# A change to a kernel

A Trainium2 kernel in Tile for eight cores. Each change is traced through the code before it is run; then its result is given, and at the end why.

## The reference

~~~python
import math
import jax, jax.numpy as jnp
from jax import lax
import numpy as np
D_MODEL = 1024
BATCH = 1
SEQ = 512
DEPTH = 2
N_MIXERS = 2
SSM_GROUP = 16
SSM_GROUPS = D_MODEL // SSM_GROUP
SSM_STATE = 64
CONV_WIDTH = 3
FFN_HIDDEN = ((8 * D_MODEL + 3 * 256 - 1) // (3 * 256)) * 256
N_SSM_LAYERS = (DEPTH + 1) // 2
N_CONV_LAYERS = DEPTH // 2
RMS_EPS = 1e-6
DT_MIN = 1e-3
DT_MAX = 1e-1
kernel_name = "hybrid_s5_shortconv_adaln"
def rms_norm(x, g):
    x32 = x.astype(jnp.float32)
    y = x32 * lax.rsqrt(jnp.mean(x32 * x32, axis=-1, keepdims=True) + RMS_EPS)
    return (y * g.astype(jnp.float32)).astype(x.dtype)
def modulate(h, shift, scale):
    return h * (1.0 + scale) + shift
def _ssm_combine(e1, e2):
    a1r, a1i, b1r, b1i = e1
    a2r, a2i, b2r, b2i = e2
    ar = a2r * a1r - a2i * a1i
    ai = a2r * a1i + a2i * a1r
    br = a2r * b1r - a2i * b1i + b2r
    bi = a2r * b1i + a2i * b1r + b2i
    return (ar, ai, br, bi)
def s5_mixer(h, a_re, a_im, log_step, b_re, b_im, c_re, c_im, d, w_out):
    bsz, seqlen, _ = h.shape
    f32 = jnp.float32
    u = h.astype(f32).reshape(bsz, seqlen, SSM_GROUPS, SSM_GROUP)
    lr = jnp.minimum(a_re.astype(f32), -1e-4)
    li = a_im.astype(f32)
    dt = jnp.exp(log_step.astype(f32))[:, None]
    mag = jnp.exp(lr * dt)
    abr = mag * jnp.cos(li * dt)
    abi = mag * jnp.sin(li * dt)
    den = lr * lr + li * li
    qr = ((abr - 1.0) * lr + abi * li) / den
    qi = (abi * lr - (abr - 1.0) * li) / den
    br, bim = b_re.astype(f32), b_im.astype(f32)
    bbar_re = qr[..., None] * br - qi[..., None] * bim
    bbar_im = qr[..., None] * bim + qi[..., None] * br
    bu_re = jnp.einsum('blgh,gph->blgp', u, bbar_re)
    bu_im = jnp.einsum('blgh,gph->blgp', u, bbar_im)
    a_r = jnp.broadcast_to(abr[None, None], (1, seqlen, SSM_GROUPS, SSM_STATE))
    a_i = jnp.broadcast_to(abi[None, None], (1, seqlen, SSM_GROUPS, SSM_STATE))
    _, _, xr, xi = lax.associative_scan(_ssm_combine, (a_r, a_i, bu_re, bu_im), axis=1)
    y = (jnp.einsum('ghp,blgp->blgh', c_re.astype(f32), xr)
         - jnp.einsum('ghp,blgp->blgh', c_im.astype(f32), xi))
    y = y.reshape(bsz, seqlen, D_MODEL) + d.astype(f32) * h.astype(f32)
    y = jax.nn.gelu(y).astype(h.dtype)
    val, gate = jnp.split(y @ w_out, 2, axis=-1)
    return val * jax.nn.sigmoid(gate)
def short_conv_mixer(h, w_in, conv_w, w_out):
    bg, cg, v = jnp.split(h @ w_in, 3, axis=-1)
    cv = cg * v
    conv = lax.conv_general_dilated(
        cv, conv_w[:, None, :].astype(cv.dtype), window_strides=(1,),
        padding=[(CONV_WIDTH - 1, 0)], dimension_numbers=('NWC', 'WIO', 'NWC'),
        feature_group_count=D_MODEL)
    return (bg * conv) @ w_out
def swiglu(h, w_in, w_out):
    g, u = jnp.split(h @ w_in, 2, axis=-1)
    return (jax.nn.silu(g) * u) @ w_out
def setup_float32(seed: int = 0) -> dict:
    key = jax.random.key(0)
    ks = jax.random.split(key, 24)
    D, G, P, H, F = D_MODEL, SSM_GROUPS, SSM_STATE, SSM_GROUP, FFN_HIDDEN
    nrm = jax.random.normal
    x = nrm(ks[0], (BATCH, SEQ, D), jnp.float32)
    c = nrm(ks[1], (BATCH, D), jnp.float32)
    norm1_g = 1.0 + 0.02 * nrm(ks[2], (DEPTH, D), jnp.float32)
    norm2_g = 1.0 + 0.02 * nrm(ks[3], (DEPTH, D), jnp.float32)
    w_ada = 0.5 * D ** -0.5 * nrm(ks[4], (DEPTH, D, 6 * D), jnp.float32)
    b_ada = 0.01 * nrm(ks[5], (DEPTH, 6 * D), jnp.float32)
    n_idx = jnp.arange(P, dtype=jnp.float32)
    ssm_a_re = -0.5 + 0.01 * nrm(ks[6], (N_SSM_LAYERS, G, P), jnp.float32)
    ssm_a_im = math.pi * n_idx + 0.01 * nrm(ks[7], (N_SSM_LAYERS, G, P), jnp.float32)
    ssm_log_step = jax.random.uniform(ks[8], (N_SSM_LAYERS, G), jnp.float32,
                                      math.log(DT_MIN), math.log(DT_MAX))
    ssm_b_re = (2 * H) ** -0.5 * nrm(ks[9], (N_SSM_LAYERS, G, P, H), jnp.float32)
    ssm_b_im = (2 * H) ** -0.5 * nrm(ks[10], (N_SSM_LAYERS, G, P, H), jnp.float32)
    ssm_c_re = (2 * P) ** -0.5 * nrm(ks[11], (N_SSM_LAYERS, G, H, P), jnp.float32)
    ssm_c_im = (2 * P) ** -0.5 * nrm(ks[12], (N_SSM_LAYERS, G, H, P), jnp.float32)
    ssm_d = nrm(ks[13], (N_SSM_LAYERS, D), jnp.float32)
    ssm_w_out = D ** -0.5 * nrm(ks[14], (N_SSM_LAYERS, D, 2 * D), jnp.float32)
    conv_w_in = D ** -0.5 * nrm(ks[15], (N_CONV_LAYERS, D, 3 * D), jnp.float32)
    conv_w = CONV_WIDTH ** -0.5 * nrm(ks[16], (N_CONV_LAYERS, CONV_WIDTH, D), jnp.float32)
    conv_w_out = D ** -0.5 * nrm(ks[17], (N_CONV_LAYERS, D, D), jnp.float32)
    w_ffn_in = D ** -0.5 * nrm(ks[18], (DEPTH, D, 2 * F), jnp.float32)
    w_ffn_out = F ** -0.5 * nrm(ks[19], (DEPTH, F, D), jnp.float32)
    final_g = 1.0 + 0.02 * nrm(ks[20], (D,), jnp.float32)
    return {"x": x, "c": c, "norm1_g": norm1_g, "norm2_g": norm2_g,
            "w_ada": w_ada, "b_ada": b_ada,
            "ssm_a_re": ssm_a_re, "ssm_a_im": ssm_a_im, "ssm_log_step": ssm_log_step,
            "ssm_b_re": ssm_b_re, "ssm_b_im": ssm_b_im,
            "ssm_c_re": ssm_c_re, "ssm_c_im": ssm_c_im,
            "ssm_d": ssm_d, "ssm_w_out": ssm_w_out,
            "conv_w_in": conv_w_in, "conv_w": conv_w, "conv_w_out": conv_w_out,
            "w_ffn_in": w_ffn_in, "w_ffn_out": w_ffn_out, "final_g": final_g}
def reference_float32(x, c, norm1_g, norm2_g, w_ada, b_ada,
              ssm_a_re, ssm_a_im, ssm_log_step, ssm_b_re, ssm_b_im,
              ssm_c_re, ssm_c_im, ssm_d, ssm_w_out,
              conv_w_in, conv_w, conv_w_out,
              w_ffn_in, w_ffn_out, final_g):
    c_act = jax.nn.silu(c)
    for i in range(DEPTH):
        mods = c_act @ w_ada[i] + b_ada[i]
        sh1, sc1, g1, sh2, sc2, g2 = [m[:, None, :] for m in jnp.split(mods, 6, axis=-1)]
        h = modulate(rms_norm(x, norm1_g[i]), sh1, sc1)
        j = i // N_MIXERS
        if i % N_MIXERS == 0:
            mix = s5_mixer(h, ssm_a_re[j], ssm_a_im[j], ssm_log_step[j],
                           ssm_b_re[j], ssm_b_im[j], ssm_c_re[j], ssm_c_im[j],
                           ssm_d[j], ssm_w_out[j])
        else:
            mix = short_conv_mixer(h, conv_w_in[j], conv_w[j], conv_w_out[j])
        x = x + g1 * mix
        h = modulate(rms_norm(x, norm2_g[i]), sh2, sc2)
        x = x + g2 * swiglu(h, w_ffn_in[i], w_ffn_out[i])
    return rms_norm(x, final_g)
_drawn_inputs = setup_float32
def setup_float32(seed=0):
    import zlib
    import numpy as np
    out = dict(_drawn_inputs(seed))
    spreads = {}
    factors = {'norm1_g': 4.748,
     'norm2_g': 6.627,
     'b_ada': 3.072,
     'ssm_a_re': 64.0,
     'ssm_a_im': 51.432,
     'ssm_log_step': 58.864,
     'ssm_b_re': 64.0,
     'ssm_b_im': 64.0,
     'ssm_c_re': 64.0,
     'ssm_c_im': 64.0,
     'final_g': 8.783}
    for name, (base, spread) in spreads.items():
        noise = np.random.default_rng([zlib.crc32(name.encode()), seed]).standard_normal(out[name].shape)
        drawn = base * np.exp(spread * noise) if base else spread * noise
        out[name] = __import__('jax').numpy.asarray(drawn.astype(out[name].dtype))
    for name, factor in factors.items():
        out[name] = (out[name] * factor).astype(out[name].dtype)
    return out
def setup_inputs():
    return {k: jnp.asarray(v).astype(jnp.bfloat16) for k, v in setup_float32(0).items()}
def reference(**inputs):
    out = reference_float32(**{k: v.astype(jnp.float32) for k, v in inputs.items()})
    return jax.tree.map(lambda v: v.astype(jnp.bfloat16), out)
~~~

## The kernel

This version passes the check below. Parts that the changes do not touch are left out, as marked.

~~~python
from contextlib import ExitStack
import concourse.bass as bass
from concourse import mybir
F32 = mybir.dt.float32
BF16 = mybir.dt.bfloat16
AF = mybir.ActivationFunctionType
ALU = mybir.AluOpType
D = 1024
L = 512
H = 2
TH = L // H
FS = 352
FT = (128, 128, 96)
T = 8
NC = L // T
CH = NC // H
MAGIC = 12582912.0
TWO_PI = 6.283185307179586
C1 = 6.28125
C2 = 0.0019350051879882812
C3 = TWO_PI - C1 - C2
EPS = 1e-6
def input_shard_spec():
    c = ("core_a", "core_b", "hbm")
    return {
# ... lines 26 to 40 left out
def kernel(tc, ins, outs):
    nc = tc.nc
    out = outs[0]
    v, s, g, te, sy = nc.vector, nc.scalar, nc.gpsimd, nc.tensor, nc.sync
    pid = sy.partition_id()
# ... lines 46 to 52 left out
    ):
        ep_cm = tc.sbuf_pool(name="early", bufs=1)
        ep = ep_cm.__enter__()
        def psum(shape, dt=F32, name="ps"):
            return pp.tile(shape, dt, name=name, tag="ps")
        rowsA = cp.tile([33, 128], BF16, name="rowsA")
        rowsB = cp.tile([12, 128], BF16, name="rowsB")
        ls42 = cp.tile([4, 2], BF16, name="ls42")
        sy.dma_start(out=rowsA[0:8, :], in_=ins["c"].rearrange("o (k p) -> (o k) p", p=128))
        xt = ep.tile([128, 4, D], BF16, name="xt")
        xo = wp.tile([128, 4, 128], BF16, name="xo")
        xv = ins["x"][0].rearrange("(t p) d -> p t d", p=128)
        wada = wp.tile([128, 2, 6, 8, 128], BF16, name="wada")
        adav = ins["w_ada"].rearrange("l (k p) (m c) -> p l m k c", p=128, m=6)
        def load_ada(l, m):
            sy.dma_start(out=wada[:, l, m], in_=adav[:, l, m, :, bass.ds(own, 128)])
        for t in range(4):
            s.dma_start(out=xt[:, t], in_=xv[:, t])
        g.dma_start(out=ls42[:], in_=ins["ssm_log_step"][0].rearrange("(q e) -> q e", e=2))
        g.dma_start(out=rowsB[4:8, :], in_=ins["ssm_a_re"][0].rearrange("(q e) p -> q (e p)", e=2))
        g.dma_start(out=rowsB[8:12, :], in_=ins["ssm_a_im"][0].rearrange("(q e) p -> q (e p)", e=2))
        load_ada(0, 0)
        load_ada(0, 1)
        sy.dma_start(out=xo[:], in_=xv[:, :, bass.ds(own, 128)])
        sy.dma_start(
            out=rowsA[8:20, :],
            in_=ins["b_ada"].rearrange("l (m c) -> (l m) c", m=6)[:, bass.ds(own, 128)],
        )
        for i, (nm, n) in enumerate((("norm1_g", 2), ("norm2_g", 2))):
            g.dma_start(out=rowsA[20 + 2 * i : 22 + 2 * i, :], in_=ins[nm][:, :])
        g.dma_start(out=rowsA[24:25, :], in_=ins["ssm_d"][:, :])
        g.dma_start(out=rowsA[25:28, :], in_=ins["conv_w"][0])
        g.dma_start(out=rowsA[28:29, :], in_=ins["final_g"].rearrange("(o c) -> o c", o=1))
        Br = cp.tile([128, 4, 16], BF16, name="Br")
        Bi = cp.tile([128, 4, 16], BF16, name="Bi")
        Cin = ep.tile([128, 2, 2, 64], BF16, name="Cin")
        g.dma_start(out=Br[:], in_=ins["ssm_b_re"][0].rearrange("(q e) p h -> (e p) q h", e=2))
        g.dma_start(out=Bi[:], in_=ins["ssm_b_im"][0].rearrange("(q e) p h -> (e p) q h", e=2))
        for r, nm in enumerate(("ssm_c_re", "ssm_c_im")):
            cv_ = ins[nm][0].rearrange("g h p -> (g h) p")
            for e in range(2):
                g.dma_start(out=Cin[:, r, e, :], in_=cv_)
        for m in range(2, 6):
            load_ada(0, m)
        wglu = wp.tile([128, 8, 2, 128], BF16, name="wglu")
        gv = ins["ssm_w_out"][0].rearrange("(k p) (m c) -> p k m c", p=128, m=2)
        for m in range(2):
            sy.dma_start(out=wglu[:, :, m, :], in_=gv[:, :, m, bass.ds(own, 128)])
        wfi = [wp.tile([128, 8, 2, FS], BF16, name="wfi0"), None]
        wfo = [wp.tile([128, 8, 3, 128], BF16, name="wfo0"), None]
        wci = wp.tile([128, 8, 3, 128], BF16, name="wci")
        wco = wp.tile([128, 8, 128], BF16, name="wco")
        def load_ffn(l):
            fv = ins["w_ffn_in"][l].rearrange("(k p) (m c) -> p k m c", p=128, m=2)
            for m in range(2):
                sy.dma_start(out=wfi[l][:, :, m, :], in_=fv[:, :, m, bass.ds(pid * FS, FS)])
            for kt in range(3):
                r = FT[kt]
                ov = ins["w_ffn_out"][l].rearrange("(r f) c -> f r c", r=8)
                sy.dma_start(out=wfo[l][0:r, :, kt, :], in_=ov[kt * 128 : kt * 128 + r])
        load_ada(1, 0)
        load_ada(1, 1)
        load_ada(1, 3)
        load_ada(1, 4)
        load_ffn(0)
        cvv = ins["conv_w_in"][0].rearrange("(k p) (m c) -> p k m c", p=128, m=3)
        for m in range(3):
            sy.dma_start(out=wci[:, :, m, :], in_=cvv[:, :, m, bass.ds(own, 128)])
        load_ada(1, 2)
        sy.dma_start(out=wco[:], in_=ins["conv_w_out"][0].rearrange("(k p) c -> p k c", p=128))
        load_ada(1, 5)
        ident_f = cp.tile([128, 128], F32, name="ident_f")
        ident = cp.tile([128, 128], BF16, name="ident")
        ones_f = cp.tile([128, 128], F32, name="ones_f")
        ones_b = cp.tile([128, 1], BF16, name="ones_b")
        mhalf = cp.tile([128, 4], F32, name="mhalf")
        mult = cp.tile([128, 74], F32, name="mult")
        g.memset(ones_f[:], 1.0)
        g.memset(ones_b[:], 1.0)
        g.memset(mhalf[:], -0.5)
        g.affine_select(out=ident_f[:], in_=ones_f[:], pattern=[[1, 128]], compare_op=ALU.is_equal,
                        fill=0.0, base=0, channel_multiplier=-1)
        g.tensor_copy(out=ident[:], in_=ident_f[:])
        g.iota(mult[:, 0:9], pattern=[[1, 9]], base=0, channel_multiplier=0, allow_small_or_imprecise_dtypes=True)
        g.memset(mult[:, 9:10], 0.5)
        g.iota(mult[:, 10:74], pattern=[[8, 64]], base=0, channel_multiplier=0, allow_small_or_imprecise_dtypes=True)
        v.tensor_copy(out=rowsB[0:4, :].rearrange("q (e p) -> q e p", e=2),
                      in_=ls42[:].unsqueeze(2).to_broadcast([4, 2, 64]))
        psB = psum([128, 12], BF16)
        te.transpose(psB[:], rowsB[:], ident[0:12, 0:12])
        colB = cp.tile([128, 12], F32, name="colB")
        v.tensor_copy(out=colB[:], in_=psB[:])
        psA = psum([128, 29], BF16)
        te.transpose(psA[:, 0:8], rowsA[0:8, :], ident[0:8, 0:8])
        cact = cp.tile([128, 8], BF16, name="cact")
        dt = cp.tile([128, 4], F32, name="dt")
        s.activation(out=dt[:], in_=colB[:, 0:4], func=AF.Exp)
        s.activation(out=cact[:], in_=psA[:, 0:8], func=AF.Silu)
        psA2 = psum([128, 29], BF16)
        te.transpose(psA2[:], rowsA[0:29, :], ident[0:29, 0:29])
        colA = cp.tile([128, 29], F32, name="colA")
        v.tensor_copy(out=colA[:], in_=psA2[:])
        def t4(name):
            return cp.tile([128, 4], F32, name=name)
# ... lines 157 to 166 left out
        NM = 74
        ang = ep.tile([128, 2, 4, NM], F32, name="ang")
        rnd = ep.tile([128, 2, 4, NM], F32, name="rnd")
        trig = ep.tile([128, 2, 4, NM], F32, name="trig")
# ... lines 171 to 176 left out
        earg = cp.tile([128, 4, 9], F32, name="earg")
        v.tensor_tensor(out=earg[:], in0=mult[:, 0:9].unsqueeze(1).to_broadcast([128, 4, 9]),
                        in1=xx[:].unsqueeze(2).to_broadcast([128, 4, 9]), op=ALU.mult)
        mag = cp.tile([128, 4, 9], F32, name="mag")
# ... lines 181 to 184 left out
        A = cp.tile([128, 2, 4, 9], F32, name="A")
# ... lines 186 to 209 left out
        Bb = cp.tile([128, 2, 4, 16], F32, name="Bb")
        m1 = cp.tile([128, 4, 16], F32, name="m1")
        m2 = cp.tile([128, 4, 16], F32, name="m2")
# ... lines 213 to 218 left out
        BS = ep.tile([128, 2, 9, 4, 2, 16], BF16, name="BS")
        g.memset(BS[:].rearrange("p a b c d e -> p (a b c d e)"), 0.0)
        p1 = ep.tile([128, 8, 4, 16], F32, name="p1")
        p2 = ep.tile([128, 8, 4, 16], F32, name="p2")
        p3 = ep.tile([128, 8, 4, 16], F32, name="p3")
        p4 = ep.tile([128, 8, 4, 16], F32, name="p4")
        def bpow(a):
            return a[:, :, 0:8].rearrange("p q j -> p j q").unsqueeze(3).to_broadcast([128, 8, 4, 16])
        def bb(r):
            return Bb[:, r].unsqueeze(1).to_broadcast([128, 8, 4, 16])
        v.tensor_tensor(out=p1[:], in0=bb(0), in1=bpow(Are), op=ALU.mult)
# ... lines 230 to 236 left out
        BT = ep.tile([128, 2, 8, 128], BF16, name="BT")
# ... lines 238 to 243 left out
        CT = cp.tile([128, 2, 4, 16], F32, name="CT")
# ... lines 245 to 250 left out
        CC = ep.tile([128, 2, 9, 4, 2, 16], BF16, name="CC")
        g.memset(CC[:].rearrange("p a b c d e -> p (a b c d e)"), 0.0)
        def cpow(a):
            return a.rearrange("p q j -> p j q").unsqueeze(3).to_broadcast([128, 9, 4, 16])
        def cb(r):
            return CT[:, r].unsqueeze(1).to_broadcast([128, 9, 4, 16])
        c1, c2, c3, c4 = (ep.tile([128, 9, 4, 16], F32, name=f"cc{i}", tag=f"p{i + 1}") for i in range(4))
        nAre = cp.tile([128, 4, 9], F32, name="nAre")
# ... lines 259 to 267 left out
        KB = ep.tile([128, 8, 128], BF16, name="KB")
# ... lines 269 to 279 left out
        rho = ep.tile([128, 2, 4, NC], F32, name="rho")
# ... lines 281 to 285 left out
        mods = cp.tile([128, 12], F32, name="mods")
        def ada(l, m):
            i = l * 6 + m
            pm = psum([128, 1])
            for k in range(8):
                te.matmul(pm[:], lhsT=wada[:, l, m, k, :], rhs=cact[:, k : k + 1], start=(k == 0), stop=(k == 7))
            v.tensor_tensor(out=mods[:, i : i + 1], in0=pm[:], in1=colA[:, 8 + i : 9 + i], op=ALU.add)
        def mod(l, m):
            return mods[:, l * 6 + m : l * 6 + m + 1]
        def aff(dst, l, m, gcol):
            v.scalar_tensor_tensor(out=dst, in0=mod(l, m), scalar=1.0, in1=colA[:, gcol : gcol + 1],
                                   op0=ALU.add, op1=ALU.mult)
        ssq = cp.tile([128, 4], F32, name="ssq")
        junk = ep.tile([128, 2, D], BF16, name="junk")
# ... lines 300 to 307 left out
        a0 = cp.tile([128, 1], F32, name="a0")
        aff(a0[:], 0, 1, 20)
        rs0 = cp.tile([128, 4], F32, name="rs0")
        v.tensor_scalar(out=rs0[:], in0=ssq[:], scalar1=1.0 / D, scalar2=EPS, op0=ALU.mult, op1=ALU.add)
        g.tensor_tensor(out=rs0[:], in0=rs0[:], in1=mhalf[:], op=ALU.pow)
        xs = cp.tile([128, 4, 128], BF16, name="xs")
# ... lines 314 to 317 left out
        hT = ep.tile([128, T, NC], BF16, name="hT")
        v.tensor_scalar(out=hT[:], in0=px[:].rearrange("p a b -> p (a b)").rearrange("p (c t) -> p t c", t=T),
                        scalar1=a0[:], scalar2=mod(0, 0), op0=ALU.mult, op1=ALU.add)
        xr = [cp.tile([128, L], F32, name=f"xr{i}") for i in range(4)]
# ... lines 322 to 324 left out
        s.copy(out=xr[0][:], in_=px2[:].rearrange("p a b -> p (a b)"))
        FW = 128 + 2
        src, dst, names = {}, {}, []
        def xbuf(n, ss, ds_, dt, share=None, ssrc=None):
            names.append(n)
            src[n] = ssrc if ssrc is not None else xp.tile(ss, dt, name=f"s_{n}")
            dst[n] = dst[share] if share else xp.tile(ds_, dt, name=f"d_{n}")
        xbuf("md", [128, 3], [128, 8, 3], F32)
        for h in range(H):
# ... lines 334 to 340 left out
            xbuf(f"fin{h}", [128, FW], [128, 8, FW], F32)
        uniq = list({id(t): t for t in dst.values()}.values())
        with tc.collective(replica_groups=[list(range(8))], sems=len(names),
                           shared_outs=[t[:] for t in uniq]) as cc:
            sem = dict(zip(names, cc.sems))
            def send(n):
                inc = cc.remote_dma_broadcast_einops(dst[n][:], src[n][:], remote_sem=sem[n], repeat="R p f -> S p R f")
                cc.wait_inc(sem[n], inc, acquire=[dst[n][:]])
            Y = psum([128, T, NC])
            for j in range(T):
                te.matmul(Y[:, j:T, :], lhsT=KB[:, j, :], rhs=hT[:, 0 : T - j, :], start=(j == 0), stop=False,
                          skip_group_check=True)
            T1 = ep.tile([128, 2, 4, NC], F32, name="T1", tag="p1")
            T2 = ep.tile([128, 2, 4, NC], F32, name="T2", tag="p2")
            for q in range(4):
                qs = slice(32 * q, 32 * q + 32)
                Sq = psum([128, 2, NC])
                for r in range(2):
                    for t in range(T):
                        te.matmul(Sq[:, r, :], lhsT=BT[qs, r, T - 1 - t, :], rhs=hT[qs, t, :],
                                  start=(t == 0), stop=(t == T - 1))
                v.tensor_tensor(out=T1[:, :, q], in0=Sq[:], in1=cosT[:, q].unsqueeze(1).to_broadcast([128, 2, NC]), op=ALU.mult)
                v.tensor_tensor(out=T2[:, :, q], in0=Sq[:], in1=sinT[:, q].unsqueeze(1).to_broadcast([128, 2, NC]), op=ALU.mult)
            W = ep.tile([128, 2, 4, NC], F32, name="W", tag="p3")
            v.tensor_tensor(out=W[:, 0], in0=T1[:, 0], in1=T2[:, 1], op=ALU.add)
            v.tensor_tensor(out=W[:, 1], in0=T1[:, 1], in1=T2[:, 0], op=ALU.subtract)
            V = ep.tile([128, 2, 4, NC], F32, name="V", tag="p4")
            v.tensor_tensor_scan(out=V[:].rearrange("p a b c -> p (a b c)"), data0=rho[:].rearrange("p a b c -> p (a b c)"),
                                 data1=W[:].rearrange("p a b c -> p (a b c)"), initial=0.0, op0=ALU.mult, op1=ALU.add)
            U1 = ep.tile([128, 2, 4, NC], F32, name="U1", tag="p1")
            U2 = ep.tile([128, 2, 4, NC], F32, name="U2", tag="p2")
            v.tensor_tensor(out=U1[:], in0=V[:], in1=cosT.unsqueeze(1).to_broadcast([128, 2, 4, NC]), op=ALU.mult)
            g.tensor_tensor(out=U2[:], in0=V[:], in1=sinT.unsqueeze(1).to_broadcast([128, 2, 4, NC]), op=ALU.mult)
            X = ep.tile([128, 2, 4, NC + 1], BF16, name="X")
            g.memset(X[:, :, :, 0:1], 0.0)
            v.tensor_tensor(out=X[:, 0, :, 1:], in0=U1[:, 0], in1=U2[:, 1], op=ALU.subtract)
            v.tensor_tensor(out=X[:, 1, :, 1:], in0=U1[:, 1], in1=U2[:, 0], op=ALU.add)
            for h in range(H):
                for q in range(4):
                    qs = slice(32 * q, 32 * q + 32)
                    for t in range(T):
                        for r in range(2):
                            te.matmul(Y[qs, t, h * CH : (h + 1) * CH],
                                      lhsT=CC[:, r, t + 1, q].rearrange("p a b -> p (a b)"),
                                      rhs=X[:, r, q, h * CH : (h + 1) * CH], start=False,
                                      stop=True, skip_group_check=True)
            for h in range(H):
                s.activation(out=src[f"y{h}"][:].rearrange("p (c t) -> p t c", t=T), in_=Y[:, :, h * CH : (h + 1) * CH],
                             func=AF.Gelu_apprx_tanh)
                send(f"y{h}")
            ep_cm.__exit__(None, None, None)
            kp = stack.enter_context(tc.sbuf_pool(name="work", bufs=2, reuse_waits="tile"))
            wl = stack.enter_context(tc.sbuf_pool(name="late", bufs=1, reuse_waits="tile"))
            wfi[1] = wl.tile([128, 8, 2, FS], BF16, name="wfi1")
            wfo[1] = wl.tile([128, 8, 3, 128], BF16, name="wfo1")
            load_ffn(1)
            for m in range(2, 6):
                ada(0, m)
            for m in (0, 1, 3, 4, 2, 5):
                ada(1, m)
            norms = ((0, 4, 3, 22), (1, 1, 0, 21), (1, 4, 3, 23))
            for i, (l, ms, mb, gc) in enumerate(norms):
                v.tensor_copy(out=src["md"][:, i : i + 1], in_=mod(l, mb))
            send("md")
            g1h = cp.tile([128, 1], F32, name="g1h")
            v.tensor_scalar_mul(out=g1h[:], in0=mod(0, 2), scalar1=0.5)
            av = cp.tile([128, 3], F32, name="av")
            gav = cp.tile([128, 3], F32, name="gav")
# ... lines 409 to 412 left out
            xa_ = [cp.tile([128, L], F32, name=f"xa{i}") for i in range(2)]
            s.activation(out=xa_[0][:], in_=xr[0][:], func=AF.Copy, scale=av[:, 0:1])
            shb = cp.tile([128, 3, 8], BF16, name="shb")
            for i in range(3):
                v.tensor_copy(out=shb[:, i], in_=dst["md"][:, :, i])
            def bias_of(w, ni, cols, name):
                b = cp.tile([128, len(cols)], F32, name=name)
                pb = psum([128, len(cols)])
                v.memset(pb[:], 0.0)
                for i, (m, c0, cn) in enumerate(cols):
                    for k in range(8):
                        te.matmul(pb[0:cn, i : i + 1], lhsT=w[:, k, m, c0 : c0 + cn], rhs=shb[:, ni, k : k + 1],
                                  start=(k == 0), stop=(k == 7), skip_group_check=True)
                v.tensor_copy(out=b[:], in_=pb[:])
                return b
            fcols = [(m, 128 * i, FT[i]) for i in range(3) for m in range(2)]
            bf = [None, None]
            bf[0] = bias_of(wfi[0], 0, fcols, "bf0")
            def rms_rows(sname):
                rs = kp.tile([128, 2], F32, name="rs")
                v.reduce_sum(out=rs[:], in_=dst[sname][:].rearrange("p r t -> p t r"), axis=mybir.AxisListType.X)
                v.tensor_scalar(out=rs[:], in0=rs[:], scalar1=1.0 / D, scalar2=EPS, op0=ALU.mult, op1=ALU.add)
                g.tensor_tensor(out=rs[:], in0=rs[:], in1=mhalf[:, 0:2], op=ALU.pow)
                dg = kp.tile([128, 2, 128], F32, name="dg")
                v.tensor_tensor(out=dg[:], in0=ident_f[:].unsqueeze(1).to_broadcast([128, 2, 128]),
                                in1=rs[:].unsqueeze(2).to_broadcast([128, 2, 128]), op=ALU.mult)
                pr = psum([128, TH])
                te.matmul(pr[:], lhsT=ones_f[:], rhs=dg[:].rearrange("p a b -> p (a b)"), start=True, stop=True)
                rb = kp.tile([128, TH], F32, name="rb")
                s.copy(out=rb[:], in_=pr[:])
                return rb
            def mm8(w, xa, c0, cn, m):
                p = psum([128, TH])
                for k in range(8):
                    te.matmul(p[0:cn], lhsT=w[:, k, m, c0 : c0 + cn], rhs=xa[:, k, :], start=(k == 0), stop=(k == 7))
                return p
            def ffn_in(l, h, xname, sname, b):
                xa = dst[xname]
                rb = None
                for i in range(3):
                    n = FT[i]
                    pg = mm8(wfi[l], xa, 128 * i, n, 0)
                    pu = mm8(wfi[l], xa, 128 * i, n, 1)
                    if rb is None:
                        rb = rms_rows(sname)
                    an = f"a{l}{i}{h}"
                    tg = kp.tile([128, TH], F32, name="tg")
                    v.tensor_tensor(out=tg[0:n], in0=pg[0:n], in1=rb[0:n], op=ALU.mult)
                    sg = kp.tile([128, TH], F32, name="sg")
                    s.activation(out=sg[0:n], in_=tg[0:n], func=AF.Silu, bias=b[0:n, 2 * i : 2 * i + 1])
                    tu = kp.tile([128, TH], F32, name="tu")
                    v.tensor_tensor(out=tu[0:n], in0=pu[0:n], in1=rb[0:n], op=ALU.mult)
                    v.scalar_tensor_tensor(out=src[an][:], in0=tu[0:n], scalar=b[0:n, 2 * i + 1 : 2 * i + 2],
                                           in1=sg[0:n], op0=ALU.add, op1=ALU.mult)
                    send(an)
            def residual(i, pz, h):
                hs = slice(h * TH, (h + 1) * TH)
                xn, sn = f"x{i + 1}{h}", f"s{i + 1}{h}"
                xb = xa_[i % 2]
                v.scalar_tensor_tensor(out=src[xn][:], in0=pz, scalar=gav[:, i : i + 1], in1=xb[:, hs], op0=ALU.mult, op1=ALU.add)
                send(xn)
                v.scalar_tensor_tensor(out=xr[i + 1][:, hs], in0=pz, scalar=gates[i], in1=xr[i][:, hs], op0=ALU.mult, op1=ALU.add)
                sq = kp.tile([128, TH], BF16, name="sq")
                s.activation(out=sq[:], in_=xr[i + 1][:, hs], func=AF.Square)
                pst = psum([128, 2])
                for t in range(2):
                    te.matmul(pst[:, t : t + 1], lhsT=sq[:, t * 128 : t * 128 + 128], rhs=ones_b[:], start=True, stop=True)
                v.tensor_copy(out=src[sn][:], in_=pst[:])
                send(sn)
                if i < 2:
                    s.activation(out=xa_[(i + 1) % 2][:, hs], in_=xr[i + 1][:, hs], func=AF.Copy, scale=av[:, i + 1 : i + 2])
            for h in range(H):
                ya = dst[f"y{h}"]
                pg = mm8(wglu, ya, 0, 128, 1)
                pv = mm8(wglu, ya, 0, 128, 0)
                tg = kp.tile([128, TH], F32, name="tg")
                s.activation(out=tg[:], in_=pg[:], func=AF.Tanh, scale=0.5)
                mix = kp.tile([128, TH], F32, name="mix")
                v.scalar_tensor_tensor(out=mix[:], in0=tg[:], scalar=1.0, in1=pv[:], op0=ALU.add, op1=ALU.mult)
                residual(0, mix[:], h)
            for h in range(H):
                ffn_in(0, h, f"x1{h}", f"s1{h}", bf[0])
            for h in range(H):
                po = psum([128, TH])
                for i in range(3):
                    for r in range(8):
                        te.matmul(po[:], lhsT=wfo[0][0 : FT[i], r, i, :], rhs=dst[f"a0{i}{h}"][:, r, :],
                                  start=(i == 0 and r == 0), stop=(i == 2 and r == 7))
                residual(1, po[:], h)
            bc = bias_of(wci, 1, [(m, 0, 128) for m in range(3)], "bc")
            bf[1] = bias_of(wfi[1], 2, fcols, "bf1")
            dgw = cp.tile([128, 3, 128], BF16, name="dgw")
            for j in range(3):
                v.tensor_scalar_mul(out=dgw[:, j], in0=ident_f[:], scalar1=colA[:, 25 + j : 26 + j])
            cvb = cp.tile([128, L + 2], BF16, name="cvb")
            v.memset(cvb[:, 0:2], 0.0)
            tbs = []
            for h in range(H):
                xa = dst[f"x2{h}"]
                pcg = mm8(wci, xa, 0, 128, 1)
                pvv = mm8(wci, xa, 0, 128, 2)
                rb = rms_rows(f"s2{h}")
                pbg = mm8(wci, xa, 0, 128, 0)
                tcg = kp.tile([128, TH], F32, name="tg")
                v.tensor_tensor(out=tcg[:], in0=pcg[:], in1=rb[:], op=ALU.mult)
                scg = kp.tile([128, TH], F32, name="sg")
                s.activation(out=scg[:], in_=tcg[:], func=AF.Identity, bias=bc[:, 1:2])
                tv = kp.tile([128, TH], F32, name="tu")
                v.tensor_tensor(out=tv[:], in0=pvv[:], in1=rb[:], op=ALU.mult)
                v.scalar_tensor_tensor(out=cvb[:, 2 + h * TH : 2 + (h + 1) * TH], in0=tv[:], scalar=bc[:, 2:3],
                                       in1=scg[:], op0=ALU.add, op1=ALU.mult)
                tb = kp.tile([128, TH], F32, name="mix")
                v.tensor_tensor(out=tb[:], in0=pbg[:], in1=rb[:], op=ALU.mult)
                pcv = psum([128, TH])
                for j in range(3):
                    te.matmul(pcv[:], lhsT=dgw[:, j], rhs=cvb[:, h * TH + j : h * TH + j + TH], start=(j == 0), stop=(j == 2))
                v.scalar_tensor_tensor(out=src[f"cv{h}"][:], in0=tb[:], scalar=bc[:, 0:1], in1=pcv[:],
                                       op0=ALU.add, op1=ALU.mult)
                send(f"cv{h}")
            dgg = kp.tile([128, 2, 128], F32, name="dg")
            for j, col in enumerate((mod(1, 5), colA[:, 28:29])):
                v.tensor_scalar_mul(out=dgg[:, j], in0=ident_f[:], scalar1=col)
            pgr = psum([128, 256])
            te.matmul(pgr[:], lhsT=ones_f[:], rhs=dgg[:].rearrange("p a b -> p (a b)"), start=True, stop=True)
            grow = cp.tile([128, 2, 128], F32, name="grow")
            s.copy(out=grow[:].rearrange("p a b -> p (a b)"), in_=pgr[:])
            for i in range(3):
                n = FT[i]
                v.tensor_tensor(out=wfo[1][0:n, :, i, :], in0=wfo[1][0:n, :, i, :],
                                in1=grow[0:n, 0].unsqueeze(1).to_broadcast([n, 8, 128]), op=ALU.mult)
            for h in range(H):
                ca = dst[f"cv{h}"]
                po = psum([128, TH])
                for k in range(8):
                    te.matmul(po[:], lhsT=wco[:, k], rhs=ca[:, k, :], start=(k == 0), stop=(k == 7))
                residual(2, po[:], h)
            for h in range(H):
                ffn_in(1, h, f"x3{h}", f"s3{h}", bf[1])
            for h in range(H):
                po = psum([128, 2, 128])
                for t in range(2):
                    ts = slice(h * TH + t * 128, h * TH + t * 128 + 128)
                    te.matmul(po[:, t], lhsT=xr[3][:, ts], rhs=ident_f[:], start=True, stop=False, skip_group_check=True)
                    for i in range(3):
                        for r in range(8):
                            te.matmul(po[:, t], lhsT=dst[f"a1{i}{h}"][:, r, t * 128 : t * 128 + 128],
                                      rhs=wfo[1][0 : FT[i], r, i, :], start=False, stop=(i == 2 and r == 7),
                                      skip_group_check=True)
                fs = src[f"fin{h}"]
                q4 = kp.tile([128, 128], BF16, name="q4")
                for t in range(2):
                    s.activation(out=q4[:], in_=po[:, t], func=AF.Square, accum_out=fs[:, 128 + t : 129 + t])
                v.tensor_tensor(out=fs[:, 0:128].bitcast(BF16).rearrange("p (a b) -> p a b", a=2), in0=po[:],
                                in1=grow[:, 1].unsqueeze(1).to_broadcast([128, 2, 128]), op=ALU.mult)
                send(f"fin{h}")
            for h in range(H):
                fd = dst[f"fin{h}"]
                tot = kp.tile([128, 2], F32, name="tot")
                v.reduce_sum(out=tot[:], in_=fd[:, :, 128:130].rearrange("p r t -> p t r"),
# ... lines 572 to 574 left out
                for t in range(2):
                    ot = kp.tile([128, 8, 128], BF16, name="ot")
                    zin = fd[:, :, t * 64 : t * 64 + 64].bitcast(BF16)
                    r0 = h * TH + t * 128
                    ov = out[0, r0 : r0 + 128, :]
                    if t == 0:
                        v.tensor_scalar_mul(out=ot[:], in0=zin, scalar1=tot[:, t : t + 1])
                        sy.dma_start(out=ov, in_=ot[:].rearrange("p a b -> p (a b)"))
                    else:
                        s.activation(out=ot[:], in_=zin, func=AF.Copy, scale=tot[:, t : t + 1])
                        s.dma_start(out=ov, in_=ot[:].rearrange("p a b -> p (a b)"))
~~~

## The check

Each version is built for the chip and then run in the instruction-level simulator with its race detector on. The run must end, and the outputs must be finite and agree with the reference within bounds. A version can fail by a data race, a semaphore race, a deadlock, NaN or inf, wrong values, a read of memory that it has not written, or a refusal by the build. The simulator fills memory that was never written with NaN and refuses most reads of bytes that still belong to an earlier tile. Tile gives a tile its slot at its first write; tiles of one tag take their slots in the order in which the code first writes them, while other ready work may be reordered; a deadlock over slots is found when the kernel is built.

## Change 1, to the kernel above

~~~diff
--- before.py
+++ after.py
@@ -102,14 +102,23 @@
         wfo = [wp.tile([128, 8, 3, 128], BF16, name="wfo0"), None]
         wci = wp.tile([128, 8, 3, 128], BF16, name="wci")
         wco = wp.tile([128, 8, 128], BF16, name="wco")
+        def load_fi(l, m, after=False):
+            fv = ins["w_ffn_in"][l].rearrange("(k p) (m c) -> p k m c", p=128, m=2)
+            for k in range(0, 8, 4):
+                if after:
+                    v.memset(wfi[l][:, k : k + 4, m, 0:1], 0.0)
+                sy.dma_start(out=wfi[l][:, k : k + 4, m, :], in_=fv[:, k : k + 4, m, bass.ds(pid * FS, FS)])
+        def load_fo(l, kt, after=False):
+            r = FT[kt]
+            if after:
+                v.memset(wfo[l][0:r, :, kt, 0:1], 0.0)
+            ov = ins["w_ffn_out"][l].rearrange("(r f) c -> f r c", r=8)
+            sy.dma_start(out=wfo[l][0:r, :, kt, :], in_=ov[kt * 128 : kt * 128 + r])
         def load_ffn(l):
-            fv = ins["w_ffn_in"][l].rearrange("(k p) (m c) -> p k m c", p=128, m=2)
             for m in range(2):
-                sy.dma_start(out=wfi[l][:, :, m, :], in_=fv[:, :, m, bass.ds(pid * FS, FS)])
+                load_fi(l, m)
             for kt in range(3):
-                r = FT[kt]
-                ov = ins["w_ffn_out"][l].rearrange("(r f) c -> f r c", r=8)
-                sy.dma_start(out=wfo[l][0:r, :, kt, :], in_=ov[kt * 128 : kt * 128 + r])
+                load_fo(l, kt)
         load_ada(1, 0)
         load_ada(1, 1)
         load_ada(1, 3)
@@ -388,12 +397,13 @@
                 s.activation(out=src[f"y{h}"][:].rearrange("p (c t) -> p t c", t=T), in_=Y[:, :, h * CH : (h + 1) * CH],
                              func=AF.Gelu_apprx_tanh)
                 send(f"y{h}")
+            warm = cp.tile([128, 1], F32, name="warm")
+            s.activation(out=warm[:], in_=ones_f[:, 0:1], func=AF.Silu)
             ep_cm.__exit__(None, None, None)
             kp = stack.enter_context(tc.sbuf_pool(name="work", bufs=2, reuse_waits="tile"))
             wl = stack.enter_context(tc.sbuf_pool(name="late", bufs=1, reuse_waits="tile"))
             wfi[1] = wl.tile([128, 8, 2, FS], BF16, name="wfi1")
             wfo[1] = wl.tile([128, 8, 3, 128], BF16, name="wfo1")
-            load_ffn(1)
             for m in range(2, 6):
                 ada(0, m)
             for m in (0, 1, 3, 4, 2, 5):
@@ -427,7 +437,10 @@
                 return b
             fcols = [(m, 128 * i, FT[i]) for i in range(3) for m in range(2)]
             bf = [None, None]
-            bf[0] = bias_of(wfi[0], 0, fcols, "bf0")
+            def heat(n):
+                ph = psum([128, 512], F32, name="ph")
+                for _ in range(n):
+                    te.matmul(ph[:], lhsT=ident[:], rhs=wglu[:, 0:2].rearrange("p a b c -> p (a b c)"), start=True, stop=True)
             def rms_rows(sname):
                 rs = kp.tile([128, 2], F32, name="rs")
                 v.reduce_sum(out=rs[:], in_=dst[sname][:].rearrange("p r t -> p t r"), axis=mybir.AxisListType.X)
@@ -446,13 +459,18 @@
                 for k in range(8):
                     te.matmul(p[0:cn], lhsT=w[:, k, m, c0 : c0 + cn], rhs=xa[:, k, :], start=(k == 0), stop=(k == 7))
                 return p
-            def ffn_in(l, h, xname, sname, b):
+            def ffn_in(l, h, xname, sname, b, hooks=()):
                 xa = dst[xname]
                 rb = None
+                hooks = dict(hooks)
                 for i in range(3):
                     n = FT[i]
                     pg = mm8(wfi[l], xa, 128 * i, n, 0)
+                    if 2 * i in hooks:
+                        hooks[2 * i]()
                     pu = mm8(wfi[l], xa, 128 * i, n, 1)
+                    if 2 * i + 1 in hooks:
+                        hooks[2 * i + 1]()
                     if rb is None:
                         rb = rms_rows(sname)
                     an = f"a{l}{i}{h}"
@@ -474,13 +492,18 @@
                 v.scalar_tensor_tensor(out=xr[i + 1][:, hs], in0=pz, scalar=gates[i], in1=xr[i][:, hs], op0=ALU.mult, op1=ALU.add)
                 sq = kp.tile([128, TH], BF16, name="sq")
                 s.activation(out=sq[:], in_=xr[i + 1][:, hs], func=AF.Square)
-                pst = psum([128, 2])
-                for t in range(2):
-                    te.matmul(pst[:, t : t + 1], lhsT=sq[:, t * 128 : t * 128 + 128], rhs=ones_b[:], start=True, stop=True)
-                v.tensor_copy(out=src[sn][:], in_=pst[:])
-                send(sn)
                 if i < 2:
                     s.activation(out=xa_[(i + 1) % 2][:, hs], in_=xr[i + 1][:, hs], func=AF.Copy, scale=av[:, i + 1 : i + 2])
+                def stat():
+                    pst = psum([128, 2])
+                    for t in range(2):
+                        te.matmul(pst[:, t : t + 1], lhsT=sq[:, t * 128 : t * 128 + 128], rhs=ones_b[:], start=True, stop=True)
+                    s.copy(out=src[sn][:], in_=pst[:])
+                    send(sn)
+                return stat
+            stats = []
+            pgv = []
+            heat(6)
             for h in range(H):
                 ya = dst[f"y{h}"]
                 pg = mm8(wglu, ya, 0, 128, 1)
@@ -489,30 +512,33 @@
                 s.activation(out=tg[:], in_=pg[:], func=AF.Tanh, scale=0.5)
                 mix = kp.tile([128, TH], F32, name="mix")
                 v.scalar_tensor_tensor(out=mix[:], in0=tg[:], scalar=1.0, in1=pv[:], op0=ALU.add, op1=ALU.mult)
-                residual(0, mix[:], h)
-            for h in range(H):
-                ffn_in(0, h, f"x1{h}", f"s1{h}", bf[0])
+                stats.append(residual(0, mix[:], h))
+            stats[0]()
+            bf[0] = bias_of(wfi[0], 0, fcols, "bf0")
+            load_fi(1, 0, after=True)
+            load_fi(1, 1, after=True)
+            heat(3)
+            ffn_in(0, 0, "x10", "s10", bf[0], [(0, stats[1])])
+            ffn_in(0, 1, "x11", "s11", bf[0])
+            load_fo(1, 0, after=True)
+            stats = []
             for h in range(H):
                 po = psum([128, TH])
                 for i in range(3):
                     for r in range(8):
                         te.matmul(po[:], lhsT=wfo[0][0 : FT[i], r, i, :], rhs=dst[f"a0{i}{h}"][:, r, :],
                                   start=(i == 0 and r == 0), stop=(i == 2 and r == 7))
-                residual(1, po[:], h)
+                    if h == 1 and i == 0:
+                        stats[0]()
+                stats.append(residual(1, po[:], h))
+                load_fo(1, 1 + h, after=True)
             bc = bias_of(wci, 1, [(m, 0, 128) for m in range(3)], "bc")
-            bf[1] = bias_of(wfi[1], 2, fcols, "bf1")
             dgw = cp.tile([128, 3, 128], BF16, name="dgw")
             for j in range(3):
                 v.tensor_scalar_mul(out=dgw[:, j], in0=ident_f[:], scalar1=colA[:, 25 + j : 26 + j])
             cvb = cp.tile([128, L + 2], BF16, name="cvb")
             v.memset(cvb[:, 0:2], 0.0)
-            tbs = []
-            for h in range(H):
-                xa = dst[f"x2{h}"]
-                pcg = mm8(wci, xa, 0, 128, 1)
-                pvv = mm8(wci, xa, 0, 128, 2)
-                rb = rms_rows(f"s2{h}")
-                pbg = mm8(wci, xa, 0, 128, 0)
+            def conv_gate(h, pcg, pvv, rb):
                 tcg = kp.tile([128, TH], F32, name="tg")
                 v.tensor_tensor(out=tcg[:], in0=pcg[:], in1=rb[:], op=ALU.mult)
                 scg = kp.tile([128, TH], F32, name="sg")
@@ -521,14 +547,30 @@
                 v.tensor_tensor(out=tv[:], in0=pvv[:], in1=rb[:], op=ALU.mult)
                 v.scalar_tensor_tensor(out=cvb[:, 2 + h * TH : 2 + (h + 1) * TH], in0=tv[:], scalar=bc[:, 2:3],
                                        in1=scg[:], op0=ALU.add, op1=ALU.mult)
-                tb = kp.tile([128, TH], F32, name="mix")
-                v.tensor_tensor(out=tb[:], in0=pbg[:], in1=rb[:], op=ALU.mult)
+            def conv_out(h, pbg, rb):
                 pcv = psum([128, TH])
                 for j in range(3):
                     te.matmul(pcv[:], lhsT=dgw[:, j], rhs=cvb[:, h * TH + j : h * TH + j + TH], start=(j == 0), stop=(j == 2))
+                tb = kp.tile([128, TH], F32, name="mix")
+                v.tensor_tensor(out=tb[:], in0=pbg[:], in1=rb[:], op=ALU.mult)
                 v.scalar_tensor_tensor(out=src[f"cv{h}"][:], in0=tb[:], scalar=bc[:, 0:1], in1=pcv[:],
                                        op0=ALU.add, op1=ALU.mult)
                 send(f"cv{h}")
+            xa, xb_ = dst["x20"], dst["x21"]
+            pcg = mm8(wci, xa, 0, 128, 1)
+            stats[1]()
+            pvv = mm8(wci, xa, 0, 128, 2)
+            rb = rms_rows("s20")
+            pbg = mm8(wci, xa, 0, 128, 0)
+            conv_gate(0, pcg, pvv, rb)
+            pcg1 = mm8(wci, xb_, 0, 128, 1)
+            conv_out(0, pbg, rb)
+            pvv1 = mm8(wci, xb_, 0, 128, 2)
+            rb1 = rms_rows("s21")
+            pbg1 = mm8(wci, xb_, 0, 128, 0)
+            conv_gate(1, pcg1, pvv1, rb1)
+            bf[1] = bias_of(wfi[1], 2, fcols, "bf1")
+            conv_out(1, pbg1, rb1)
             dgg = kp.tile([128, 2, 128], F32, name="dg")
             for j, col in enumerate((mod(1, 5), colA[:, 28:29])):
                 v.tensor_scalar_mul(out=dgg[:, j], in0=ident_f[:], scalar1=col)
@@ -536,34 +578,43 @@
             te.matmul(pgr[:], lhsT=ones_f[:], rhs=dgg[:].rearrange("p a b -> p (a b)"), start=True, stop=True)
             grow = cp.tile([128, 2, 128], F32, name="grow")
             s.copy(out=grow[:].rearrange("p a b -> p (a b)"), in_=pgr[:])
-            for i in range(3):
+            def fold_out(i):
                 n = FT[i]
                 v.tensor_tensor(out=wfo[1][0:n, :, i, :], in0=wfo[1][0:n, :, i, :],
                                 in1=grow[0:n, 0].unsqueeze(1).to_broadcast([n, 8, 128]), op=ALU.mult)
+            fold_out(0)
+            stats = []
             for h in range(H):
                 ca = dst[f"cv{h}"]
                 po = psum([128, TH])
                 for k in range(8):
                     te.matmul(po[:], lhsT=wco[:, k], rhs=ca[:, k, :], start=(k == 0), stop=(k == 7))
-                residual(2, po[:], h)
+                stats.append(residual(2, po[:], h))
+                if h == 0:
+                    heat(2)
+                    stats[0]()
+                else:
+                    fold_out(1)
+            heat(3)
+            ffn_in(1, 0, "x30", "s30", bf[1], [(0, stats[1])])
+            fold_out(2)
+            ffn_in(1, 1, "x31", "s31", bf[1])
             for h in range(H):
-                ffn_in(1, h, f"x3{h}", f"s3{h}", bf[1])
-            for h in range(H):
-                po = psum([128, 2, 128])
+                po = [psum([128, 128]) for _ in range(2)]
                 for t in range(2):
                     ts = slice(h * TH + t * 128, h * TH + t * 128 + 128)
-                    te.matmul(po[:, t], lhsT=xr[3][:, ts], rhs=ident_f[:], start=True, stop=False, skip_group_check=True)
-                    for i in range(3):
+                    te.matmul(po[t][:], lhsT=xr[3][:, ts], rhs=ident_f[:], start=True, stop=False, skip_group_check=True)
+                for i in range(3):
+                    for t in range(2):
                         for r in range(8):
-                            te.matmul(po[:, t], lhsT=dst[f"a1{i}{h}"][:, r, t * 128 : t * 128 + 128],
+                            te.matmul(po[t][:], lhsT=dst[f"a1{i}{h}"][:, r, t * 128 : t * 128 + 128],
                                       rhs=wfo[1][0 : FT[i], r, i, :], start=False, stop=(i == 2 and r == 7),
                                       skip_group_check=True)
                 fs = src[f"fin{h}"]
                 q4 = kp.tile([128, 128], BF16, name="q4")
                 for t in range(2):
-                    s.activation(out=q4[:], in_=po[:, t], func=AF.Square, accum_out=fs[:, 128 + t : 129 + t])
-                v.tensor_tensor(out=fs[:, 0:128].bitcast(BF16).rearrange("p (a b) -> p a b", a=2), in0=po[:],
-                                in1=grow[:, 1].unsqueeze(1).to_broadcast([128, 2, 128]), op=ALU.mult)
+                    s.activation(out=q4[:], in_=po[t][:], func=AF.Square, accum_out=fs[:, 128 + t : 129 + t])
+                    v.tensor_tensor(out=fs[:, 64 * t : 64 * t + 64].bitcast(BF16), in0=po[t][:], in1=grow[:, 1], op=ALU.mult)
                 send(f"fin{h}")
             for h in range(H):
                 fd = dst[f"fin{h}"]
~~~

### Trace

1. Hunks in order.
 - `load_fi`/`load_fo` split `load_ffn`. `load_fi` halves k. With `after=True`, each piece is preceded by a one-column `v.memset`.
 - `warm`, a [128,1] tile in `cp`, is added. `load_ffn(1)` is dropped from the place after `ep_cm.__exit__`.
 - `heat(n)` is added: a `ps` tile `ph` [128,512]. `bf[0]` moves later.
 - `ffn_in` takes `hooks`. `residual` returns `stat`, and the copy of `pst` moves to ScalarE.
 - The GLU, FFN 0 and convolution sections are reordered. `bf[1]` moves; `fold_out(i)` splits the fold.
 - The last `po` becomes two tiles. The `fs` product is written per t.

2. Does every byte of `wfi[1]` and `wfo[1]` have a writer before its first reader? `load_fi(1, m, after=True)` for m=0 and 1 runs k=0 and 4, so columns k 0:4 and 4:8 of both m are written. That covers 8·2·352 elements. Both calls stand before `bf[1] = bias_of(wfi[1], ...)` and `ffn_in(1, ...)`. `load_fo(1, 0)` comes after `ffn_in(0, 1)`; `load_fo(1, 1 + h)` gives kt=1 and 2. `fold_out(0)`, `(1)` and `(2)` all come after these. With r=96 at kt=2, readers take `0:FT[i]`, also 96. All bytes that are read have a writer.

3. Can the memset land after the DMA, or a DMA run before the early pool's bytes are free? Each DMA covers the column its own memset wrote, so Tile makes a write-after-write wait from VectorE to the DMA. The tile's first write is the first memset. The second piece's memset follows it on VectorE, and its DMA waits on that. The early tiles' users all stand before the exit in code, so nothing waits on a later instruction. The memset operand [128,4,1] bf16 is in SBUF and legal.

4. Layer 0 also uses `load_fi`: `wfi[0][:, 0:4, m, :]` and `4:8` against `fv[:, k : k + 4, m, ds]`. Both sides are 128×4×352, so two DMAs replace one and cover the same bytes.

5. `heat`: `wglu[:, 0:2]` is 2·2·128 = 512 columns bf16, and `ident` is 128×128 bf16. The output is 512·4 = 2048 bytes, exactly one bank. Each matmul has start and stop. Repeated writes from one TensorE queue land in issue order, as the Trainium skill's PSUM page states. Nothing reads `ph`, so no value depends on it; its release needs only its own matmuls. `wglu` was loaded by DMA well before.

6. Deferred `stat` against the two `sq` slots. Layer 0: `sq`#1 takes slot 0 and #2 slot 1. `stats[0]()` reads #1 after the loop; `stats[1]` reads #2 in hook 0 of `ffn_in(0, 0)`. `sq`#3 (layer 1, h=0) needs #1 read: done. `sq`#4 needs #2 read: done. `stats[0]()` for #3 comes at h=1, i=0, before `sq`#4. `stats[1]()` for #4 comes after `pcg` in the convolution. `sq`#5 and #6 follow these. At most two are outstanding, so no slot is wanted before its reader is written. `sq` and `sn` are locals of each `residual` call, so the closures do not mix; the rebinding of `stats` comes after the old entries are used.

7. Is each statistic sent before it is read? `s10` goes out before `ffn_in(0, 0)`, and `s11` in its hook, ahead of `rms_rows("s11")`. `s20` goes during h=1 of the output product, `s21` before `rms_rows("s20")`. `s30` is sent at h=0, `s31` in the hook of `ffn_in(1, 0)`. Each name is sent once, on its own semaphore `sem[n]`, so no other send can fill its count. All cores trace the same order, and hook 0 waits only for data that the preceding sends supply. No cycle appears.

8. Shared destinations: `xbuf` can share a `dst`, but the names are in left-out lines. Does a moved read outlive a plausible reuse? Reads of `x1h` and `s1h` feed `a0ih`; all `a0ih` feed `x2h`. Reads of `x2h` and `s2h` feed `cvh`, and `cvh` feeds `x3h`. The reorder keeps these data chains per h; the actual sharing and any `ssrc` are not judged.

9. `xa_`: `residual(0)` reads `xa_[0]` and writes `xa_[1]`; `residual(1)` does the reverse. Moving the write ahead of `stat` changes no operand. `s.copy` from `pst` reads PSUM on ScalarE, which is legal.

10. PSUM slots. Convolution first writes run `pcg`, `pst`, `pvv`, `pr`, `pbg`, `pcg1`, `pcv`, `pvv1`, `pr1`, `pbg1`, `pb`, `pcv1`. `pcg` and `pvv` are read by `conv_gate(0)` before `pcg1`; `pbg` is read in `conv_out(0)`, beside `pcg1` and `pcv`. Around `bias_of(wfi[1])` only `pbg1` is held, with `pb` then `pcv1`. Three or so live tiles at each point. The pool's depth is in a left-out line, but the old `ffn_in` already held `pg`, `pu` and `pr` together. In the output product `po` is held while `pst` is written: two.

11. `kp` tags in the convolution: `rb` is last read in `conv_out(0)`, before `rb1` is created. `conv_out(1)` reads `rb1`. `tg`, `sg`, `tu` and `mix` each have two slots and readers in order. `cvb` columns 256 and 257, needed by h=1, are written by `conv_gate(0)`; h=0 with j=2 reads up to column 257, also written by it.

12. Final `po`: two tiles, so two banks. For each t the `xr` matmul has start=True and clears only its own bank; the later 24 matmuls have start=False and accumulate there. Interleaving t inside i therefore cannot clear the other's bits. The Trainium skill's PSUM page warns that, of two groups open at once in the same bank and quadrant, the second group's start clears the first group's bits; that does not apply to separate banks. `fs[:, 64 * t : 64 * t + 64].bitcast(BF16)` is 128 wide, matching `po[t]` and `grow[:, 1]`. ScalarE's Square and VectorE's product both read `po[t]`'s bank; Tile serializes two engines on one bank. The old code had the same pair on one tile, under that tracking.

13. `bf[0]` now stands before its first use in `ffn_in(0, 0)`; `shb` is written long before. `dgg` uses tag `dg` after `rms_rows("s21")`, whose tiles are read earlier in the code. `warm` adds 4 data bytes per partition and reads `ones_f`, written at the start.

14. Forecast: no failing place is found. The riskiest new access is the late first write of `wfi[1]` in the space of the early pool; Tile makes its writes wait for the early tiles' users on those bytes, and the overlap of each `v.memset(wfi[l][:, k : k + 4, m, 0:1], 0.0)` with its own DMA orders that pair. The remaining doubt lies in the left-out sharing and pool depth. A pass is expected.

Verdict before the run: it passes the check (chance of passing: 84 in 100).

### Result

The version passed the check.

## Why change 1 passed

A near version gave wrong values:

~~~text
AssertionError: relative error 8.580670e-01 > 2e-2
assert 0.8580670025006703 < 0.02
~~~

From that version to this one:

~~~diff
--- before.py
+++ after.py
@@ -601,12 +601,12 @@
             ffn_in(1, 1, "x31", "s31", bf[1])
             for h in range(H):
-                po = psum([128, 2, 128])
+                po = [psum([128, 128]) for _ in range(2)]
                 for t in range(2):
                     ts = slice(h * TH + t * 128, h * TH + t * 128 + 128)
-                    te.matmul(po[:, t], lhsT=xr[3][:, ts], rhs=ident_f[:], start=True, stop=False, skip_group_check=True)
+                    te.matmul(po[t][:], lhsT=xr[3][:, ts], rhs=ident_f[:], start=True, stop=False, skip_group_check=True)
                 for i in range(3):
                     for t in range(2):
                         for r in range(8):
-                            te.matmul(po[:, t], lhsT=dst[f"a1{i}{h}"][:, r, t * 128 : t * 128 + 128],
+                            te.matmul(po[t][:], lhsT=dst[f"a1{i}{h}"][:, r, t * 128 : t * 128 + 128],
                                       rhs=wfo[1][0 : FT[i], r, i, :], start=False, stop=(i == 2 and r == 7),
                                       skip_group_check=True)
@@ -614,7 +614,6 @@
                 q4 = kp.tile([128, 128], BF16, name="q4")
                 for t in range(2):
-                    s.activation(out=q4[:], in_=po[:, t], func=AF.Square, accum_out=fs[:, 128 + t : 129 + t])
-                v.tensor_tensor(out=fs[:, 0:128].bitcast(BF16).rearrange("p (a b) -> p a b", a=2), in0=po[:],
-                                in1=grow[:, 1].unsqueeze(1).to_broadcast([128, 2, 128]), op=ALU.mult)
+                    s.activation(out=q4[:], in_=po[t][:], func=AF.Square, accum_out=fs[:, 128 + t : 129 + t])
+                    v.tensor_tensor(out=fs[:, 64 * t : 64 * t + 64].bitcast(BF16), in0=po[t][:], in1=grow[:, 1], op=ALU.mult)
                 send(f"fin{h}")
             for h in range(H):
~~~

The easiest place to break was the final output product. Change 1 moves the `t` loop inside `for i in range(3)`, so two accumulation groups are open at once. It stays right because `po = [psum([128, 128]) for _ in range(2)]` gives each group its own tile, and two live PSUM tiles never share a bank.

The near version kept `po = psum([128, 2, 128])`: 1024 bytes per partition, both halves in one 2 KiB bank, on all four quadrants. It issued the `start=True` matmul on `po[:, 0]`, then the one on `po[:, 1]`. The Trainium skill's PSUM page states the deciding rule: a first matmul clears the written bits of the whole bank in the quadrants it writes, not only of its columns. The second start therefore cleared the bits of `po[:, 0]`. Its next `start=False` matmul overwrote the `xr[3]` part instead of adding, so the residual was lost for t = 0 of each h. The loss is finite and large, which fits `relative error 8.580670e-01`; the message names no location, but every line that differs concerns `po`, and the split reads and products of `po[t]` compute the same values as before, so the shared bank is the fault that the repair removes.

The kernel before the change also held both halves in one bank, but finished t = 0's 24 accumulating matmuls before t = 1's start.

On a chip. No chip run of this version is shown, and a pass in the simulator leaves that open.

The trace in hindsight. The forecast was right. Step 12 decided it: separate banks, one start each, 24 accumulating matmuls per t, as 3·8 recounts.

Step 6 mislabels `sq`#3 as "layer 1": it belongs to `residual(1)`, which closes the FFN of layer 0. Its slot count stands.

Step 10's "Three or so live tiles at each point" holds in code order. `pr` is copied to `rb` inside `rms_rows("s20")`, before `pbg` is written, so `pcg` and `pvv` are held with `pr` and then with `pbg`: three each time. If `pr` still holds its slot when `pbg` is ready, `pbg` at most waits for that copy, which does not depend on `pbg`.

Steps 8 and 10 rested on left-out lines for destination sharing and pool depth; the pass settles both in the simulator.

To carry over. When a reordering interleaves accumulation groups that used to run one after another, check whether their outputs share a PSUM bank and quadrant, because a later group's start clears the earlier group's written bits.
